# A change to a kernel

A Trainium2 kernel in Tile. Each change is traced through the code before it is run; then its result is given, and at the end why.

## The inputs

From the reference program:

~~~python
D_MODEL = 2048
BATCH = 1
SEQ = 256
DEPTH = 1
CTX_LEN = 256
GRID_W = 64
A_HEADS = 8
A_DK = 128
A_DV = 128
A_WIDTH = A_HEADS * A_DK
B_WIDTH = 1024
CONV_W = 3
D_FF = 5632
CHUNK = 64
EPS = 1e-6
REC_COLS = 4 * A_WIDTH
IN_COLS = REC_COLS + A_WIDTH + 3 * B_WIDTH + 2 * D_MODEL
N_META = 16
BLOCK_Q = 128
SB_HEADS = 8
SB_HEAD_DIM = 128
SB_WIDTH = SB_HEADS * SB_HEAD_DIM
DIFF_HEADS = 8
DIFF_QK_DIM = 64
DIFF_V_DIM = 2 * DIFF_QK_DIM
DIFF_QK_WIDTH = DIFF_HEADS * 2 * DIFF_QK_DIM
DIFF_WIDTH = DIFF_HEADS * DIFF_V_DIM
MIX_WIDTH = SB_WIDTH + DIFF_WIDTH
IN_SIZES = (SB_WIDTH, SB_WIDTH, SB_WIDTH, SB_WIDTH,
            DIFF_QK_WIDTH, DIFF_QK_WIDTH, DIFF_WIDTH, DIFF_WIDTH)
IN_WIDTH = 4 * SB_WIDTH + 2 * DIFF_QK_WIDTH + 2 * DIFF_WIDTH
ROPE_THETA = 500000.0
ROT_DIM = DIFF_QK_DIM // 4
RMS_EPS = 1e-6
SUBLN_EPS = 1e-5
_drawn_inputs = setup_inputs
def setup_inputs(seed=0):
    out = dict(first_inputs(seed))
    for name, value in second_inputs(seed + 1).items():
        if name != "x":
            out[name + "_2"] = value
    return out
def setup_inputs(seed=0):
    import zlib
    import numpy as np
    out = dict(_drawn_inputs(seed))
    spreads = {}
    factors = {'ctx': 8.0,
     'c_ctx': 8.0,
     'norm1_g': 6.082,
     'lb_raw': 8.0,
     'a_norm_g': 8.0,
     'norm2_g': 8.0,
     'ffn_db': 8.0,
     'norm_w_2': 3.953,
     'q_norm_w_2': 8.0,
     'k_norm_w_2': 7.693,
     'lambda_q1_2': 4.045,
     'lambda_k1_2': 2.941,
     'subln_w_2': 8.0}
    for name, (base, spread) in spreads.items():
        noise = np.random.default_rng([zlib.crc32(name.encode()), seed]).standard_normal(out[name].shape)
        drawn = base * np.exp(spread * noise) if base else spread * noise
        out[name] = __import__('jax').numpy.asarray(drawn.astype(out[name].dtype))
    for name, factor in factors.items():
        out[name] = (out[name] * factor).astype(out[name].dtype)
    return out
~~~

## The kernel

This version passes the check below. Parts that the changes do not touch are left out, as marked.

~~~python
import numpy as np
import concourse.bass as bass
import concourse.tile as tile
from concourse import mybir
F32 = mybir.dt.float32
F32R = mybir.dt.float32r
I32 = mybir.dt.int32
AF = mybir.ActivationFunctionType
ALU = mybir.AluOpType
D = 2048
NT = 256
FF = 5632
META = 16
TA = META + NT
EPS = 1e-6
LEVELS = (1, 2, 4, 8, 16, 32, 64)
# ... lines 17 to 24 stand in the diff
    c[:, C_ID:C_ID + 128] = np.eye(128)
    c[:, C_TRI:C_TRI + 128] = -(p[:, None] >= p[None, :]).astype(np.float32)
    c[0::32, C_S1:C_S1 + 128] = 1.0
    c[0::32, C_S2:C_S2 + 64] = 1.0
# ... lines 29 to 43 stand in the diff
            lv[:, i] = np.eye(128)
        else:
            lv[:, i] = (p[:, None] // (2 * m) == p[None, :] // (2 * m)) & (p[:, None] // m != p[None, :] // m)
    inv = (np.float32(500000.0) ** (-np.arange(0, 16, 2, dtype=np.float32) / np.float32(16))).astype(np.float32)
    ang = (np.arange(TA, dtype=np.float32)[:, None] * inv[None, :]).astype(np.float32).astype(np.float64)
# ... lines 49 to 57 stand in the diff
        self.tc, self.nc, self.I, self.out = tc, nc, I, out
        self.dbg = dbg or (lambda *a: None)
        self.stop = stop
        self.bg = []
        self.late = None
        self.late_every = 2
        self.n_pump = 0
# ... lines 65 to 70 left out
    def t4(self, shape=(128, 4, 256), dt=F32, nm="t4_"):
        return self.p4.tile(list(shape), dt, tag="t4", name=self.nm(nm))
    def t2(self, shape=(128, 512), dt=F32, nm="t2_"):
        return self.p2.tile(list(shape), dt, tag="t2", name=self.nm(nm))
    def s1(self, shape, nm="s1_"):
        return self.ps1.tile(list(shape), F32, tag="s1", name=self.nm(nm))
    def bank(self, shape=(128, 512), nm="ps"):
        return self.pp.tile(list(shape), F32, tag="bank", name=self.nm(nm))
# ... lines 79 to 83 left out
        for _ in range(n):
# ... lines 85 to 90 left out
    def drain(self):
        while self.bg:
            self.pump()
    def blocks(self, W, r0, nkt, c0):
        nc = self.nc
        for kb in range(0, nkt, 2):
            raw = self.pw.tile([128, 2, 512], F32, tag="raw", bufs=self.n_raw, name=self.nm("raw"))
            nc.sync.dma_start(
                out=raw,
                in_=W[r0 + kb * 128:r0 + kb * 128 + 256, c0:c0 + 512].rearrange("(k p) f -> p k f", p=128),
            )
            hi = self.pw.tile([128, 2, 512], F32R, tag="whi", name=self.nm("whi"))
            lo = self.pw.tile([128, 2, 512], F32R, tag="wlo", name=self.nm("wlo"))
            nc.scalar.activation(out=hi, in_=raw, func=AF.Copy)
            nc.vector.tensor_tensor(out=lo, in0=raw, in1=hi.bitcast(F32), op=ALU.subtract)
            yield kb, hi, lo
    def gemm_ft(self, W, r0, nkt, c0, srcs, n_pump=1):
        g = self.gemm_steps(W, r0, nkt, c0, srcs)
        regs = next(g)
        for _ in g:
            self.pump(n_pump)
        return regs
    def gemm_steps(self, W, r0, nkt, c0, srcs):
        nc = self.nc
        ntot = sum(s[2] for s in srcs)
        if ntot == 256:
            banks = [self.bank((128, 2, 256)) for _ in range(2)]
            regs = [banks[j // 2][:, j % 2, :] for j in range(4)]
        else:
            banks = [self.bank() for _ in range(4)]
            regs = [b[:, 0:ntot] for b in banks]
        yield regs
        for kt, hi, lo in self.blocks(W, r0, nkt, c0):
            for j in range(4):
                for k in range(2):
                    wh = hi[:, k, j * 128:(j + 1) * 128]
                    wl = lo[:, k, j * 128:(j + 1) * 128]
                    first = kt + k == 0
                    last = kt + k == nkt - 1
                    ops = []
                    off = 0
                    for ah, al, n in srcs:
                        o = regs[j][:, off:off + n]
                        ops += [(o, wh, ah(kt + k)), (o, wh, al(kt + k)), (o, wl, ah(kt + k))]
                        off += n
                    ops.sort(key=lambda z: z[1] is wl)
                    fresh = first and (ntot != 256 or j % 2 == 0)
                    for i, (o, w, a) in enumerate(ops):
                        nc.tensor.matmul(
                            o, lhsT=w, rhs=a, start=(fresh and i == 0),
                            stop=(last and i == len(ops) - 1), skip_group_check=True,
                        )
            yield
    def gemm_tf(self, W, r0, nkt, c0, srcs, n_pump=1):
        nc = self.nc
        banks = [self.bank() for _ in srcs]
        for kt, hi, lo in self.blocks(W, r0, nkt, c0):
# ... lines 148 to 156 left out
    def split(self, x, hi, lo):
        self.nc.scalar.activation(out=hi, in_=x, func=AF.Copy)
        self.nc.vector.tensor_tensor(out=lo, in0=x, in1=hi.bitcast(F32), op=ALU.subtract)
    def src(self, his, los, a=0, b=256):
        return (lambda k: his[k // 4][:, k % 4, a:b]), (lambda k: los[k // 4][:, k % 4, a:b])
    def mat(self, o, l, r, start=True, stop=True):
        self.nc.tensor.matmul(o, lhsT=l, rhs=r, start=start, stop=stop, skip_group_check=True)
# ... lines 164 to 177 left out
        ps = self.bank((128, w))
        for j, sq in enumerate(sqs):
# ... lines 180 to 183 left out
    def spread(self, r, j, sel, ps=None):
        if ps is None:
            ps = self.bank((128, r.shape[1]))
        self.mat(ps, self.cst[32 * j:32 * j + 32, sel:sel + 128], r[32 * j:32 * j + 32, :])
        return ps
    def eps_ap(self, eps, parts):
        i = {1e-6: 0, 1e-5: 1, 1.0: 2}[eps]
        return self.eps[0:parts, i:i + 1]
# ... lines 192 to 215 left out
    def vectors(self):
        nc, I = self.nc, self.I
        self.cst = self.pc.tile([128, C_N], F32, name="cst")
        nc.sync.dma_start(out=self.cst, in_=I["k_const"])
        self.ident = self.cst[:, C_ID:C_ID + 128]
# ... lines 221 to 223 left out
        self.ones = self.pc.tile([128, 128], F32, name="ones")
# ... lines 225 to 242 left out
        sg = self.t2((128, 32), nm="sg")
# ... lines 244 to 252 left out
        def more():
# ... lines 254 to 291 left out
            nc.vector.tensor_scalar(
                out=self.lam, in0=self.lam, scalar1=0.8 - 0.6, scalar2=None, op0=ALU.add
            )
            self.sub8 = self.pc.tile([128, 1], F32, name="sub8")
# ... lines 296 to 299 left out
    def mod_block(self, c0):
        nc = self.nc
        W = self.I["w_mod"][0]
        acc = self.bank()
        for kb in range(8):
            raw = self.t4((128, 2, 512), nm="em")
            nc.sync.dma_start(
                out=raw, in_=W[kb * 256:kb * 256 + 256, c0:c0 + 512].rearrange("(k p) f -> p k f", p=128)
            )
            for j in range(2):
                i = 2 * (kb % 2) + j
                self.mat(acc[32 * i:32 * i + 32, :], self.cstat[:, 2 * kb + j, :], raw[:, j, :],
# ... lines 312 to 321 stand in the diff
        return t
    def norm1(self):
        nc, I, v = self.nc, self.I, self.vec
        tok = {}
        for si, ap in enumerate((I["x"][0], I["ctx"][0])):
            for i in range(2):
                for h in range(2):
                    tok[si, i, h] = self.load_rows(ap, i, h)
        ps_sc = self.mod_block(D)
        ssq = self.s1((128, 4, 2))
        for si in range(2):
            for i in range(2):
                for h in range(2):
                    junk = self.t4((128, 1024))
                    nc.scalar.activation(
                        out=junk, in_=tok[si, i, h], func=AF.Square,
                        accum_out=ssq[:, 2 * si + i, h:h + 1],
# ... lines 339 to 344 left out
        for si in range(2):
            for i in range(2):
                for h in range(2):
                    nc.vector.tensor_scalar(
                        out=tok[si, i, h], in0=tok[si, i, h],
                        scalar1=rstd[:, 2 * si + i:2 * si + i + 1], scalar2=None, op0=ALU.mult,
                    )
        for si in range(2):
            for g in range(4):
                xn[si, g] = self.t4()
                for b in range(2):
                    ps = self.bank((128, 2, 256))
                    for k in range(2):
                        f = 4 * g + 2 * b + k
                        for i in range(2):
                            nc.tensor.transpose(
                                ps[:, k, i * 128:(i + 1) * 128],
                                tok[si, i, f // 8][:, (f % 8) * 128:(f % 8 + 1) * 128], self.ident,
                            )
                    if si:
                        nc.vector.tensor_copy(xn[si, g][:, 2 * b:2 * b + 2, :], ps)
# ... lines 366 to 375 stand in the diff
            k0 = 4 * g
            A = self.s1((128, 4, 2))
            Bv = self.s1((128, 4, 2))
            def col(c):
                return v[:, c:c + 4].rearrange("p (k o) -> p k o", o=1).to_broadcast([128, 4, 2])
            nc.vector.tensor_tensor(out=A, in0=ps_sc, in1=col(V_BMOD + 16 + k0), op=ALU.add)
            nc.vector.tensor_scalar(out=A, in0=A, scalar1=1.0, scalar2=None, op0=ALU.add)
            nc.vector.tensor_tensor(out=A, in0=A, in1=col(V_N1 + k0), op=ALU.mult)
            ps_sh = self.mod_block(g * 512)
            nc.vector.tensor_tensor(out=Bv, in0=ps_sh, in1=col(V_BMOD + k0), op=ALU.add)
            for si in range(2):
                hf = xn[si, g]
                hi, lo = self.t4(dt=F32R), self.t4(dt=F32R)
                for k in range(4):
                    nc.vector.tensor_scalar(
                        out=hf[:, k, :], in0=hf[:, k, :], scalar1=A[:, k, si:si + 1],
                        scalar2=Bv[:, k, si:si + 1], op0=ALU.mult, op1=ALU.add,
                    )
# ... lines 394 to 404 stand in the diff
        nc, v = self.nc, self.vec
        W = self.I["w_mod"][0]
        self.mod = self.pc.tile([128, 64], F32, name="mod")
        def load(b, kb):
            raw = self.t4((128, 2, 512), nm="lm")
            nc.gpsimd.dma_start(
                out=raw, in_=W[kb * 256:kb * 256 + 256, 2 * D + b * 512:2 * D + b * 512 + 512].rearrange(
                    "(k p) f -> p k f", p=128)
# ... lines 413 to 425 stand in the diff
            eng = nc.gpsimd
            for kb in range(8):
                raw = nxt
                if (b, kb) != (15, 7):
                    nxt = load(b + (kb + 1) // 8, (kb + 1) % 8)
                for j in range(2):
                    s = self.silc[:, 0, 2 * kb + j:2 * kb + j + 1]
                    if kb == 0 and j == 0:
                        eng.tensor_scalar(out=acc, in0=raw[:, j, :], scalar1=s, scalar2=1.0, op0=ALU.mult, op1=ALU.mult)
                    else:
                        eng.tensor_scalar(out=raw[:, j, :], in0=raw[:, j, :], scalar1=s, scalar2=1.0,
                                          op0=ALU.mult, op1=ALU.mult)
                        eng.tensor_tensor(out=acc, in0=acc, in1=raw[:, j, :], op=ALU.add)
# ... lines 439 to 441 left out
            prev = acc
# ... lines 443 to 445 left out
    def scan(self, out, x):
        self.nc.vector.tensor_tensor_scan(
            out=out, data0=self.segm, data1=x, initial=0.0, op0=ALU.mult, op1=ALU.add
        )
    def recurrent(self):
        nc, I = self.nc, self.I
        W = I["w_in"][0]
        ax, ac = self.act(0), self.act(1)
        both = [ax + (256,), ac + (256,)]
        self.lvl = self.t4((128, 7, 128))
        nc.scalar.dma_start(out=self.lvl.rearrange("p a b -> p (a b)"), in_=I["k_level"])
        self.on = {}
        self.st = {}
        toks = [(lambda k, si=si, i=i: self.act(si)[0](k)[:, i * 128:(i + 1) * 128],
                 lambda k, si=si, i=i: self.act(si)[1](k)[:, i * 128:(i + 1) * 128])
                for si in range(2) for i in range(2)]
        self.late = self.late_mod()
        self.late_every = 1
# ... lines 464 to 482 stand in the diff
                    for si in range(2):
                        vt[si] = self.t4((128, 2, 512))
                        for i in range(2):
                            b = banks[2 * si + i]
                            if i:
                                nc.vector.tensor_copy(vt[si][:, i, :], b)
                            else:
# ... lines 490 to 498 stand in the diff
            self.drain()
    def silu_q(self, regs):
        nc = self.nc
        q, sg = self.t4(), self.t4()
        for j in range(4):
            nc.scalar.activation(out=sg[:, j, :], in_=regs[j], func=AF.Sigmoid)
            nc.vector.tensor_tensor(out=q[:, j, :], in0=regs[j], in1=sg[:, j, :], op=ALU.mult)
        return q
    def gates(self, g, d, p, sg):
        nc = self.nc
        k, lf = self.t2((128, 2, 256)), self.t2((128, 2, 256))
        for i in range(2):
            h = 8 * d + 4 * g + 2 * p + i
            s = sg[:, 2 * p + i, :]
            nc.vector.tensor_scalar(out=k[:, i, :], in0=s, scalar1=self.noml[:, h:h + 1],
                                    scalar2=self.oml[:, h:h + 1], op0=ALU.mult, op1=ALU.add)
            nc.scalar.activation(out=lf[:, i, :], in_=s, func=AF.Ln, scale=self.oml[:, h:h + 1],
                                 bias=self.lb[:, h:h + 1])
        return k, lf
    def ctx_state(self, g, d, sg, vt):
        nc = self.nc
        S = self.t2((128, 4, 128), nm="S")
        self.st[g, d] = S
        for p in range(2):
# ... lines 523 to 525 left out
            C = self.t2()
# ... lines 527 to 530 left out
            if d == 0:
                tot = self.s1((128, 2))
                nc.vector.tensor_tensor(out=tot, in0=Ch[:, :, 127], in1=Ch[:, :, 255], op=ALU.add)
                for h in range(2):
                    nc.scalar.activation(out=dec[:, h, 0:128], in_=Ch[:, h, 0:128], func=AF.Exp,
                                         scale=-1.0, bias=tot[:, h:h + 1])
                    nc.scalar.activation(out=dec[:, h, 128:256], in_=Ch[:, h, 128:256], func=AF.Exp,
                                         scale=-1.0, bias=Ch[:, h, 255:256])
            else:
                X = self.t2((128, 2, 256))
                nc.vector.tensor_tensor(out=X.rearrange("p h t -> p (h t)"), in0=C, in1=lfp, op=ALU.subtract)
                nc.scalar.activation(out=dec[:, :, 0:128], in_=X[:, :, 0:128], func=AF.Exp)
                for h in range(2):
                    nc.scalar.activation(out=dec[:, h, 128:256], in_=X[:, h, 128:256], func=AF.Exp,
                                         bias=Ch[:, h, 127:128])
# ... lines 546 to 565 left out
        on = self.on[g] = self.t4()
# ... lines 567 to 697 left out
    def rest(self):
        nc, v = self.nc, self.vec
        W = self.I["w_in"][0]
        self.late_every = 2
        ax = [self.act(0) + (256,)]
        tt, stt = nc.vector.tensor_tensor, nc.vector.scalar_tensor_tensor
        yb = []
        for g in range(2):
            regs = self.gemm_ft(W, 0, 16, 6144 + 512 * g, ax)
# ... lines 707 to 709 left out
            regs = self.gemm_ft(W, 0, 16, 7168 + 512 * g, ax)
# ... lines 711 to 722 left out
            regs = self.gemm_ft(W, 0, 16, 5120 + 512 * g, ax)
            for j in range(4):
                tt(out=cv[:, j, :], in0=regs[j], in1=cv[:, j, :], op=ALU.mult)
            hi, lo = self.t4(dt=F32R), self.t4(dt=F32R)
# ... lines 727 to 730 left out
        def gate(c0):
            regs = self.gemm_ft(W, 0, 16, c0, ax)
            sg = self.t4()
# ... lines 734 to 737 left out
        for n in range(4):
            sg, _ = gate(10240 + 512 * n)
            regs = self.gemm_ft(self.I["w_pb"][0], 0, 8, 512 * n, ayb)
# ... lines 741 to 743 left out
        self.drain()
        ya = []
        for g in range(2):
            sg, regs = gate(4096 + 512 * g)
# ... lines 748 to 751 left out
            hi, lo = self.t4(dt=F32R), self.t4(dt=F32R)
            self.split(sg, hi, lo)
            ya.append((hi, lo))
            self.dbg(f"ya_{g}", sg)
        aya = [self.src([a[0] for a in ya], [a[1] for a in ya]) + (256,)]
        self.xT = [self.t4() for _ in range(4)]
        self.bg.append(self.reload_x())
        mg = []
        for n in range(4):
            sg, _ = gate(8192 + 512 * n)
            regs = self.gemm_ft(self.I["w_pa"][0], 0, 8, 512 * n, aya)
            for j in range(4):
                tt(out=sg[:, j, :], in0=regs[j], in1=sg[:, j, :], op=ALU.mult)
            nc.gpsimd.tensor_tensor(out=sg, in0=sg, in1=mb[n], op=ALU.add)
            hi, lo = self.t4(dt=F32R), self.t4(dt=F32R)
            self.split(sg, hi, lo)
            mg.append((hi, lo))
            self.dbg(f"mg_{n}", sg)
        amg = [self.src([a[0] for a in mg], [a[1] for a in mg]) + (256,)]
# ... lines 771 to 786 stand in the diff
        for h in range(2):
            t = [self.load_rows(self.I["x"][0], i, h) for i in range(2)]
            yield
            for b in range(4):
                ps = self.bank((128, 2, 256))
                for k in range(2):
                    for i in range(2):
                        f = 2 * b + k
                        nc.tensor.transpose(ps[:, k, i * 128:(i + 1) * 128], t[i][:, f * 128:(f + 1) * 128], self.ident)
                k0 = (2 * b) % 4
                nc.scalar.activation(out=self.xT[2 * h + b // 2][:, k0:k0 + 2, :], in_=ps, func=AF.Copy)
                yield
    def sumsq(self, pn, x, first, last):
        nc = self.nc
        n = x.shape[2]
        sq = self.t4((128, 4, n))
        nc.scalar.activation(out=sq, in_=x, func=AF.Square)
        t = self.t2((128, 2, n)) if 2 * n <= 512 else self.t4((128, 2, n))
        nc.vector.tensor_tensor(out=t, in0=sq[:, 0:2, :], in1=sq[:, 2:4, :], op=ALU.add)
        nc.vector.tensor_tensor(out=t[:, 0, :], in0=t[:, 0, :], in1=t[:, 1, :], op=ALU.add)
        yield
        yield
        self.mat(pn, self.ones, t[:, 0, :], start=first, stop=last)
        yield
    def ffn(self):
        nc, v = self.nc, self.vec
# ... lines 813 to 832 stand in the diff
        def g4(x):
            return x.rearrange("p (a b) -> p a b", b=64)
        def wt(t, f):
            return v[:, V_DW + 44 * t + f:V_DW + 44 * t + f + 1]
        def conv(n, acc, pads, bb, hi, lo):
            def tap(j, t):
# ... lines 839 to 841 left out
            a = g4(acc[:, j, :])
            for t in taps:
                b = self.t2((128, 4, 64), nm="cb")
                nc.gpsimd.tensor_scalar(out=b, in0=tap(j, t), scalar1=wt(t, 4 * n + j), scalar2=1.0,
                                        op0=ALU.mult, op1=ALU.mult)
                nc.gpsimd.tensor_tensor(out=a, in0=a, in1=b, op=ALU.add)
            for j in range(3):
                a = g4(acc[:, j, :])
# ... lines 850 to 854 left out
            sg = self.t4()
# ... lines 856 to 865 left out
        def up(n):
            W = self.I["w_up"][0]
            regs = self.gemm_ft(W, 0, 16, 512 * n, ah)
            acc = self.t4()
            pads = []
            for j in range(4):
# ... lines 872 to 877 left out
                nc.scalar.activation(out=g4(acc[:, j, :]), in_=g4(regs[j]), func=AF.Identity,
                                     scale=wt(4, f), bias=v[:, V_DB + f:V_DB + f + 1])
                pads.append(pad)
            bb = self.t4()
            hi, lo = self.t4(dt=F32R), self.t4(dt=F32R)
            regs = self.gemm_ft(W, 0, 16, FF + 512 * n, ah, n_pump=2)
# ... lines 884 to 887 left out
        def down(n0, ys, last):
# ... lines 889 to 894 left out
            for n in range(4):
                regs = self.gemm_ft(self.I["w_down"][0], n0 * 512, 4 * len(ys), 512 * n, ay, n_pump=3)
                x = self.xT[n]
                for j in range(4):
                    k = 48 + 4 * n + j
                    stt(out=x[:, j, :], in0=regs[j], scalar=self.mod[:, k:k + 1], in1=x[:, j, :],
                        op0=ALU.mult, op1=ALU.add)
                if last:
                    last(n, x)
        down(0, [up(n) for n in range(4)], None)
        down(4, [up(n) for n in range(4, 8)], None)
        self.second_start(lambda fn: down(8, [up(n) for n in range(8, 11)], fn))
    def second_start(self, down):
        nc, v = self.nc, self.vec
        self.fw = self.pc.tile([128, 16], F32, name="fw")
# ... lines 910 to 916 stand in the diff
            xg = self.t4()
            hf = self.t4()
            for j in range(4):
                k = 4 * n + j
                nc.vector.tensor_scalar(out=xg[:, j, :], in0=x[:, j, :], scalar1=v[:, V_FG + k:V_FG + k + 1],
                                        scalar2=None, op0=ALU.mult)
                nc.scalar.activation(out=hf[:, j, :], in_=x[:, j, :], func=AF.Identity, scale=self.fw[:, k:k + 1])
            hi, lo = self.u[n]
            self.split(hf, hi[:, :, META:TA], lo[:, :, META:TA])
            self.bg.append(self.sumsq(pn, x, n == 0, n == 3))
            self.bg.append(self.sumsq(pm, xg, n == 0, n == 3))
            self.xf.append(xg)
            self.dbg(f"x2_{n}", x)
        down(fin)
        self.xT = None
        self.r1 = self.pc.tile([128, 256], F32, name="r1")
        self.rq = self.pc.tile([128, NT], F32, name="rq")
        def factors():
            r1 = self.r1
            self.rsqrt_mean(r1, pn, D, EPS)
            yield
            t = self.t2((128, 256))
            nc.vector.tensor_tensor(out=t, in0=r1, in1=r1, op=ALU.mult)
            nc.vector.tensor_tensor(out=t, in0=pm, in1=t, op=ALU.mult)
            t2 = self.t2((128, 256))
            self.rsqrt_mean(t2, t, D, EPS)
            yield
            rx = self.rr[:, META:TA]
            nc.vector.tensor_tensor(out=rx, in0=t2, in1=r1, op=ALU.mult)
            nc.vector.tensor_scalar(out=self.rq, in0=rx, scalar1=1.0 / float(np.sqrt(128.0)), scalar2=None,
                                    op0=ALU.mult)
            yield
        self.bg.append(factors())
        if self.stop == "ffn":
            self.drain()
# ... lines 952 to 961 stand in the diff
            mt = self.s1((128, 8, META))
# ... lines 963 to 976 stand in the diff
        rx = self.rr[:, META:TA]
        tt, stt = nc.vector.tensor_tensor, nc.vector.scalar_tensor_tensor
        his, los = [a[0] for a in self.u], [a[1] for a in self.u]
        sx = [self.src(his, los, META, TA) + (NT,)]
        sa = [self.src(his, los, 0, TA) + (TA,)]
        self.nones = self.pc.tile([128, 128], F32, name="nones")
        nc.gpsimd.memset(self.nones, -1.0)
        self.rope = self.t4((128, 2, TA))
        nc.scalar.dma_start(out=self.rope.rearrange("p a t -> p (a t)"), in_=I["k_rope"])
        rq = self.rq
        def proj(c0, srcs, n, scale, first=False):
            regs = self.gemm_ft(W, 0, 16, c0, srcs, n_pump=2)
            if first:
                self.drain()
            o = self.t4((128, 4, n))
            for j in range(4):
                tt(out=o[:, j, :], in0=regs[j], in1=scale, op=ALU.mult)
            return o
        def values(c0):
            o = proj(c0, sa, TA, self.rr)
            vx, vm = self.t4((128, 2, 512)), self.t2((META, 512))
# ... lines 998 to 1007 left out
        so, do = {}, {}
# ... lines 1009 to 1026 left out
        for s, c0 in ((0, 3072), (1, 7168)):
            for g in range(2):
                z = proj(c0 + 512 * g, sx, NT, rx)
                sg = self.t4()
                nc.scalar.activation(out=sg, in_=z, func=AF.Sigmoid)
                if s == 1 and g == 1:
                    self.drain()
# ... lines 1034 to 1038 left out
                hi, lo = self.t4(dt=F32R), self.t4(dt=F32R)
# ... lines 1040 to 1042 left out
        self.drain()
# ... lines 1044 to 1052 left out
    def residual(self):
        nc = self.nc
        ps = self.bank((128, 2, 128))
# ... lines 1056 to 1059 left out
        for n in range(4):
            for i in range(2):
                ps = self.bank()
                for j in range(4):
                    nc.tensor.transpose(
                        ps[:, j * 128:(j + 1) * 128], self.xf[n][:, j, i * 128:(i + 1) * 128], self.ident
                    )
                nc.scalar.activation(out=self.xft[2 * i + n // 2][:, (n % 2) * 512:(n % 2) * 512 + 512], in_=ps,
                                     func=AF.Identity, scale=rc[:, i:i + 1])
                yield
        for i in range(4):
            self.dbg(f"xft_{i}", self.xft[i])
    def stick(self, g, q, k, vv, so):
        nc = self.nc
        vx, vm = vv
        tri = self.cst[:, C_TRI:C_TRI + 128]
        def strict(x):
# ... lines 1077 to 1132 stand in the diff
    def qk_norm(self, x, wcol, t0):
        nc = self.nc
        n = x.shape[2]
        w = self.vec[:, wcol:wcol + 1]
        sq = self.t4((128, 4, n))
        nc.scalar.activation(out=sq, in_=x, func=AF.Square)
        yield
        yield
        r = self.rsqrt_rows([sq[:, j, :] for j in range(4)], self.cst[:, C_BD:C_BD + 32], 64, EPS)
        yield
# ... lines 1143 to 1162 stand in the diff
        vx, vm = vv
        N0, N1 = META + 128, TA
# ... lines 1165 to 1175 stand in the diff
                    nc.gpsimd.affine_select(out=b, in_=b, pattern=[[-1, 128]], compare_op=ALU.is_ge, fill=-1e30,
                                            base=0, channel_multiplier=1)
            yield
            mx, sm = self.s1((128, 2, 2)), self.s1((128, 2, 2))
            cut = (slice(0, N0), slice(N0, N0 + N1))
            for i in range(2):
                nc.vector.tensor_reduce(out=mx[:, i, :], in_=s[:, :, cut[i]], axis=mybir.AxisListType.X, op=ALU.max)
            nc.vector.tensor_scalar(out=mx, in0=mx, scalar1=-scale, scalar2=None, op0=ALU.mult)
            yield
            for i in range(2):
                for c in range(2):
                    nc.scalar.activation(out=s[:, c, cut[i]], in_=s[:, c, cut[i]], func=AF.Exp, scale=scale,
                                         bias=mx[:, i, c:c + 1], accum_out=sm[:, i, c:c + 1])
# ... lines 1189 to 1215 left out
        sq = self.t4()
# ... lines 1217 to 1249 left out
~~~

## The check

Each version is built for the chip and then run in the instruction-level simulator with its race detector on. The run must end, and the outputs must be finite and agree with the reference within bounds. A version can fail by a data race, a semaphore race, a deadlock, NaN or inf, wrong values, a read of memory that it has not written, or a refusal by the build. The simulator fills memory that was never written with NaN and refuses most reads of bytes that still belong to an earlier tile. Tile gives a tile its slot at its first write; tiles of one tag take their slots in the order in which the code first writes them, while other ready work may be reordered; a deadlock over slots is found when the kernel is built.

## Change 1, to the kernel above

~~~diff
--- before.py
+++ after.py
@@ -17,8 +17,8 @@
 V_C, V_CC, V_BMOD, V_N1, V_N2, V_FG, V_NW2, V_LB, V_SC = 0, 16, 32, 128, 144, 160, 176, 192, 224
 V_AN, V_SUB, V_QN, V_KN, V_LAM, V_DB, V_DW = 248, 249, 250, 251, 252, 256, 300
 V_N = V_DW + 396
-C_ID, C_TRI, C_S1, C_S2, C_PERM, C_BD, C_SEL = 0, 128, 256, 384, 512, 640, 672
-C_N = 674
+C_ID, C_TRI, C_S1, C_S2, C_BD = 0, 128, 256, 384, 512
+C_N = 544
 def _constants():
     p = np.arange(128)
     c = np.zeros((128, C_N), np.float32)
@@ -29,15 +29,6 @@
     c[16::32, C_S2 + 64:C_S2 + 128] = 1.0
     c[:64, C_BD:C_BD + 16] = 1.0
     c[64:, C_BD + 16:C_BD + 32] = 1.0
-    perm = np.zeros((128, 128), np.float32)
-    for b in (0, 64):
-        for i in range(8):
-            perm[b + 8 + i, b + i] = -1.0
-            perm[b + i, b + 8 + i] = 1.0
-    c[:, C_PERM:C_PERM + 128] = perm
-    for j in range(4):
-        c[32 * j, C_SEL] = 1.0
-        c[32 * j + 1, C_SEL + 1] = 1.0
     lv = np.zeros((128, len(LEVELS), 128), np.float32)
     for i, m in enumerate((0,) + LEVELS[:-1]):
         if m == 0:
@@ -49,9 +40,9 @@
     cs = np.zeros((128, 2, TA), np.float32)
     cs[:, 0] = 1.0
     for b in (0, 64):
-        for half in (0, 8):
+        for half, sign in ((0, -1.0), (8, 1.0)):
             cs[b + half:b + half + 8, 0] = np.cos(ang).T
-            cs[b + half:b + half + 8, 1] = np.sin(ang).T
+            cs[b + half:b + half + 8, 1] = sign * np.sin(ang).T
     return {"k_const": c, "k_level": lv.reshape(128, -1), "k_rope": cs.reshape(128, -1)}
 class Build:
     def __init__(self, tc, nc, I, out, dbg=None, stop=None):
@@ -312,10 +303,13 @@
                          start=(kb < 2), stop=(kb >= 6))
         ms = self.t2()
         nc.vector.tensor_copy(ms, acc)
-        ps = self.bank((128, 4, 2))
+        ps = self.bank((128, 4, 128))
         for s in range(4):
-            self.mat(ps[:, s, :], ms[:, s * 128:(s + 1) * 128], self.cst[:, C_SEL:C_SEL + 2])
-        return ps
+            nc.tensor.transpose(ps[:, s, :], ms[:, s * 128:(s + 1) * 128], self.ident)
+        out = self.s1((128, 4, 2))
+        nc.vector.tensor_reduce(out=out, in_=ps.rearrange("p s (j c) -> p s c j", c=32)[:, :, 0:2, :],
+                                axis=mybir.AxisListType.X, op=ALU.add)
+        return out
     def load_rows(self, ap, i, h):
         t = self.t4((128, 1024))
         self.nc.sync.dma_start(out=t, in_=ap[i * 128:(i + 1) * 128, h * 1024:(h + 1) * 1024])
@@ -366,10 +360,7 @@
                     else:
                         nc.scalar.activation(out=xn[si, g][:, 2 * b:2 * b + 2, :], in_=ps, func=AF.Copy)
         self.h = {}
-        W = I["w_in"][0]
-        ax, ac = self.act(0) + (256,), self.act(1) + (256,)
-        early = [self.gemm_steps(W, 0, 16, 1024, [ax, ac]), self.gemm_steps(W, 0, 16, 0, [ax])]
-        self.early = [next(e) for e in early]
+        self.early = {}
         for g in range(4):
             if g:
                 ps_sc = self.mod_block(D + g * 512)
@@ -394,11 +385,35 @@
                 self.split(hf, hi, lo)
                 self.h[si, g] = (hi, lo)
                 self.dbg(f"h{si}_{g}", hf)
-            for e in early:
-                next(e)
-                next(e)
+            for d, grp in ((0, 0), (1, 0)):
+                self.early_step(d, grp, g)
             if g == 0:
                 self.more_vectors()
+    def early_step(self, d, grp, g):
+        nc = self.nc
+        if g == 0:
+            self.early[d, grp] = [self.t4(), self.t4()]
+        ws = list(self.blocks(self.I["w_in"][0], g * 512, 4, 1024 + 1024 * d + 512 * grp))
+        for j in range(4):
+            ps = self.bank()
+            for b, hi, lo in ws:
+                for k in range(2):
+                    wh, wl = hi[:, k, j * 128:(j + 1) * 128], lo[:, k, j * 128:(j + 1) * 128]
+                    first, last = b + k == 0, b + k == 3
+                    for si in range(2):
+                        ah, al = self.h[si, g]
+                        ah, al = ah[:, b + k, :], al[:, b + k, :]
+                        o = ps[:, si * 256:(si + 1) * 256]
+                        self.mat(o, wh, ah, start=(first and si == 0), stop=False)
+                        self.mat(o, wh, al, start=False, stop=False)
+                        self.mat(o, wl, ah, start=False, stop=last)
+            for si in range(2):
+                e = self.early[d, grp][si][:, j, :]
+                o = ps[:, si * 256:(si + 1) * 256]
+                if g == 0:
+                    nc.scalar.activation(out=e, in_=o, func=AF.Copy)
+                else:
+                    nc.vector.tensor_tensor(out=e, in0=o, in1=e, op=ALU.add)
     def act(self, si):
         return (lambda k: self.h[si, k // 4][0][:, k % 4, :]), (lambda k: self.h[si, k // 4][1][:, k % 4, :])
     def late_mod(self):
@@ -413,13 +428,12 @@
             )
             return raw
         def total(b, acc):
-            ps = self.bank((128, 4, 2))
+            ps = self.bank((128, 4, 128))
             for s in range(4):
-                self.mat(ps[:, s, :], acc[:, s * 128:(s + 1) * 128], self.ones[:, 0:2])
-            nc.vector.tensor_tensor(
-                out=self.mod[:, 4 * b:4 * b + 4], in0=ps[:, :, 0],
-                in1=v[:, V_BMOD + 32 + 4 * b:V_BMOD + 36 + 4 * b], op=ALU.add,
-            )
+                nc.tensor.transpose(ps[:, s, :], acc[:, s * 128:(s + 1) * 128], self.ident)
+            m = self.mod[:, 4 * b:4 * b + 4]
+            nc.vector.tensor_reduce(out=m, in_=ps, axis=mybir.AxisListType.X, op=ALU.add)
+            nc.vector.tensor_tensor(out=m, in0=m, in1=v[:, V_BMOD + 32 + 4 * b:V_BMOD + 36 + 4 * b], op=ALU.add)
         nxt = load(0, 0)
         for b in range(16):
             acc = self.t2()
@@ -464,19 +478,19 @@
         for g in range(2):
             sg = {}
             vt = None
-            if g == 0:
-                q = self.silu_q(self.early[1])
             for d in range(2):
-                if g == 0 and d == 0:
-                    regs = self.early[0]
+                if (d, g) in self.early:
+                    for si in range(2):
+                        sg[d, si] = self.early[d, g][si]
+                        nc.scalar.activation(out=sg[d, si], in_=sg[d, si], func=AF.Sigmoid)
                 else:
                     regs = self.gemm_ft(W, 0, 16, 1024 + 1024 * d + 512 * g, both, n_pump=5)
-                for si in range(2):
-                    sg[d, si] = self.t4()
-                    for j in range(4):
-                        nc.scalar.activation(
-                            out=sg[d, si][:, j, :], in_=regs[j][:, si * 256:(si + 1) * 256], func=AF.Sigmoid
-                        )
+                    for si in range(2):
+                        sg[d, si] = self.t4()
+                        for j in range(4):
+                            nc.scalar.activation(
+                                out=sg[d, si][:, j, :], in_=regs[j][:, si * 256:(si + 1) * 256], func=AF.Sigmoid
+                            )
                 if d == 0:
                     banks = self.gemm_tf(W, 0, 16, 3072 + 512 * g, toks, n_pump=5)
                     vt = {}
@@ -490,9 +504,8 @@
                                 nc.scalar.activation(out=vt[si][:, i, :], in_=b, func=AF.Copy)
                         self.dbg(f"v{si}_{g}", vt[si])
                 self.bg.append(self.ctx_state(g, d, sg[d, 1], vt[1]))
-            if g:
-                regs = self.gemm_ft(W, 0, 16, 512 * g, [ax + (256,)], n_pump=5)
-                q = self.silu_q(regs)
+            regs = self.gemm_ft(W, 0, 16, 512 * g, [ax + (256,)], n_pump=5)
+            q = self.silu_q(regs)
             self.dbg(f"q_{g}", q)
             self.bg.append(self.hgrn(g, q, sg[0, 0], sg[1, 0], vt[0]))
         if self.stop == "rec":
@@ -771,16 +784,26 @@
         self.drain()
         while self.late is not None:
             self.pump()
+        self.A2 = self.pc.tile([128, 16], F32, name="A2")
+        nc.vector.tensor_scalar(out=self.A2, in0=self.mod[:, 32:48], scalar1=1.0, scalar2=None, op0=ALU.add)
+        nc.vector.tensor_tensor(out=self.A2, in0=self.A2, in1=v[:, V_N2:V_N2 + 16], op=ALU.mult)
         pn = self.bank((128, 256))
         for n in range(4):
             regs = self.gemm_ft(self.I["w_o"][0], 0, 16, 512 * n, amg)
             x1 = self.xT[n]
+            if n == 3:
+                self.drain()
+                nc.scalar.preload_act_table_set("natural_log_exp_and_others")
+                sq = self.t4()
             for j in range(4):
                 stt(out=x1[:, j, :], in0=regs[j], scalar=self.mod[:, 4 * n + j:4 * n + j + 1], in1=x1[:, j, :],
                     op0=ALU.mult, op1=ALU.add)
-            self.bg.append(self.sumsq(pn, x1, n == 0, n == 3))
+                if n == 3:
+                    nc.scalar.activation(out=sq[:, j, :], in_=x1[:, j, :], func=AF.Square)
+                    self.mat(pn, self.ones, sq[:, j, :], start=False, stop=(j == 3))
+            if n < 3:
+                self.bg.append(self.sumsq(pn, x1, n == 0, False))
             self.dbg(f"x1_{n}", x1)
-        self.drain()
         self.pn = pn
     def reload_x(self):
         nc = self.nc
@@ -813,20 +836,19 @@
         stt = nc.vector.scalar_tensor_tensor
         r = self.t2((128, 256))
         self.rsqrt_mean(r, self.pn, D, EPS)
-        A = self.pc.tile([128, 16], F32, name="A2")
-        nc.vector.tensor_scalar(out=A, in0=self.mod[:, 32:48], scalar1=1.0, scalar2=None, op0=ALU.add)
-        nc.vector.tensor_tensor(out=A, in0=A, in1=v[:, V_N2:V_N2 + 16], op=ALU.mult)
         hs = []
         for n in range(4):
             hf = self.t4()
+            hi, lo = self.t4(dt=F32R), self.t4(dt=F32R)
             for j in range(4):
                 k = 4 * n + j
-                stt(out=hf[:, j, :], in0=self.xT[n][:, j, :], scalar=A[:, k:k + 1], in1=r, op0=ALU.mult, op1=ALU.mult)
-                nc.scalar.activation(out=hf[:, j, :], in_=hf[:, j, :], func=AF.Identity, bias=self.mod[:, 16 + k:17 + k])
-            hi, lo = self.t4(dt=F32R), self.t4(dt=F32R)
-            self.split(hf, hi, lo)
+                sh = self.mod[:, 16 + k:17 + k]
+                stt(out=hf[:, j, :], in0=self.xT[n][:, j, :], scalar=self.A2[:, k:k + 1], in1=r,
+                    op0=ALU.mult, op1=ALU.mult)
+                nc.scalar.activation(out=hi[:, j, :], in_=hf[:, j, :], func=AF.Identity, bias=sh)
+                stt(out=lo[:, j, :], in0=hf[:, j, :], scalar=sh, in1=hi[:, j, :].bitcast(F32),
+                    op0=ALU.add, op1=ALU.subtract)
             hs.append((hi, lo))
-            self.dbg(f"h2_{n}", hf)
         ah = [self.src([a[0] for a in hs], [a[1] for a in hs]) + (256,)]
         ys = []
         pn = pm = None
@@ -910,7 +932,7 @@
         nc.vector.tensor_tensor(out=self.fw, in0=v[:, V_FG:V_FG + 16], in1=v[:, V_NW2:V_NW2 + 16], op=ALU.mult)
         self.u = [(self.t4((128, 4, TA), F32R), self.t4((128, 4, TA), F32R)) for _ in range(4)]
         self.rr = self.pc.tile([128, TA], F32, name="rr")
-        self.meta()
+        self.bg.append(self.meta())
         pn, pm = self.bank((128, 256)), self.bank((128, 256))
         self.xf = []
         def fin(n, x):
@@ -952,10 +974,11 @@
         self.dbg("rr", self.rr)
     def meta(self):
         nc, v = self.nc, self.vec
-        pn = self.bank((128, META))
+        sums = self.s1((128, 2, META))
         for h in range(2):
             t = self.t4((16, 1024))
-            nc.sync.dma_start(out=t, in_=self.I["meta_2"][:, h * 1024:(h + 1) * 1024])
+            nc.gpsimd.dma_start(out=t, in_=self.I["meta_2"][:, h * 1024:(h + 1) * 1024])
+            yield
             ps = self.bank((128, 8, META))
             for f in range(8):
                 nc.tensor.transpose(ps[:, f, :], t[:, f * 128:(f + 1) * 128], self.ident[0:16, 0:16])
@@ -963,14 +986,21 @@
             nc.vector.tensor_copy(mt, ps)
             sq = self.s1((128, 8, META))
             nc.scalar.activation(out=sq, in_=ps, func=AF.Square)
-            for f in range(8):
-                self.mat(pn, self.ones, sq[:, f, :], start=(h == 0 and f == 0), stop=(h == 1 and f == 7))
+            nc.vector.tensor_reduce(out=sums[:, h, :], in_=sq.rearrange("p k t -> p t k"),
+                                    axis=mybir.AxisListType.X, op=ALU.add)
+            yield
             w = v[:, V_NW2 + 8 * h:V_NW2 + 8 * h + 8].rearrange("p (k o) -> p k o", o=1)
             nc.vector.tensor_tensor(out=mt, in0=mt, in1=w.to_broadcast([128, 8, META]), op=ALU.mult)
             for g in range(2):
                 hi, lo = self.u[2 * h + g]
                 self.split(mt[:, 4 * g:4 * g + 4, :], hi[:, :, 0:META], lo[:, :, 0:META])
+            yield
+        pn = self.bank((128, META))
+        for h in range(2):
+            self.mat(pn, self.ones, sums[:, h, :], start=(h == 0), stop=(h == 1))
+        yield
         self.rsqrt_mean(self.rr[:, 0:META], pn, D, EPS)
+        yield
     def second(self):
         nc, I, v = self.nc, self.I, self.vec
         W = I["w_in_2"][0]
@@ -1077,56 +1107,74 @@
             b = x.rearrange("p (a t) -> p a t", t=128)[:, 0:3:2, :]
             nc.gpsimd.affine_select(out=b, in_=b, pattern=[[0, 2], [1, 128]], compare_op=ALU.is_ge, fill=0.0,
                                     base=-1, channel_multiplier=-1)
+        zm = self.bank((128, NT))
+        for j in range(4):
+            self.mat(zm[32 * j:32 * j + 32, :], k[:, j, 0:32], q[:, j, :], start=True, stop=False)
+        vm4 = self.t2((128, 128))
+        for j in range(4):
+            nc.gpsimd.dma_start(out=vm4[32 * j:32 * j + META, :], in_=vm[:, j * 128:(j + 1) * 128])
+        yield
+        am, spm = self.t2((128, NT)), self.t2((128, NT))
+        nc.scalar.activation(out=am, in_=zm, func=AF.Abs)
+        nc.scalar.activation(out=am, in_=am, func=AF.Exp, scale=-1.0)
+        av = []
         for p in range(2):
             heads = (2 * p, 2 * p + 1)
             zx = [self.bank((128, 384)) for _ in heads]
-            zm = self.bank((META, 2, NT))
             for i, j in enumerate(heads):
                 qh, kh = q[:, j, :], k[:, j, :]
                 self.mat(zx[i][:, 0:256], kh[:, META:META + 128], qh, start=True, stop=False)
                 self.mat(zx[i][:, 256:384], kh[:, META + 128:TA], qh[:, 128:256], start=False, stop=False)
-                self.mat(zm[:, i, :], kh[:, 0:META], qh, start=(i == 0), stop=False)
             yield
             ab, sp = self.t4((128, 2, 384)), self.t4((128, 2, 384))
-            am, spm = self.t2((META, 2, NT)), self.t2((META, 2, NT))
             for i in range(2):
                 nc.scalar.activation(out=ab[:, i, :], in_=zx[i], func=AF.Abs)
-            nc.scalar.activation(out=am, in_=zm, func=AF.Abs)
-            for x in (ab, am):
-                nc.scalar.activation(out=x, in_=x, func=AF.Exp, scale=-1.0)
-            yield
-            for x in (ab, am):
-                nc.scalar.activation(out=x, in_=x, func=AF.Ln, bias=self.eps_ap(1.0, x.shape[0]))
+            nc.scalar.activation(out=ab, in_=ab, func=AF.Exp, scale=-1.0)
+            yield
+            nc.scalar.activation(out=ab, in_=ab, func=AF.Ln, bias=self.eps_ap(1.0, 128))
             for i in range(2):
                 nc.vector.scalar_tensor_tensor(out=sp[:, i, :], in0=zx[i], scalar=0.0, in1=ab[:, i, :],
                                                op0=ALU.max, op1=ALU.add)
                 strict(sp[:, i, :])
-            nc.vector.scalar_tensor_tensor(out=spm, in0=zm, scalar=0.0, in1=am, op0=ALU.max, op1=ALU.add)
-            yield
-            yield
-            for i in range(2):
+            if p == 0:
+                nc.scalar.activation(out=am, in_=am, func=AF.Ln, bias=self.eps_ap(1.0, 128))
+                nc.vector.scalar_tensor_tensor(out=spm, in0=zm, scalar=0.0, in1=am, op0=ALU.max, op1=ALU.add)
+            yield
+            yield
+            for i, j in enumerate(heads):
                 s = sp[:, i, :]
+                m = slice(32 * j, 32 * j + 32)
                 self.mat(zx[i][:, 0:256], tri, s[:, 0:256], start=False, stop=False)
                 self.mat(zx[i][:, 128:256], self.nones, s[:, 256:384], start=False, stop=False)
                 self.mat(zx[i][:, 256:384], tri, s[:, 256:384], start=False, stop=True)
-                self.mat(zm[:, i, :], tri[0:META, 0:META], spm[:, i, :], start=False, stop=False)
-                self.mat(zm[:, i, :], self.nones[:, 0:META], s[:, 0:256], start=False, stop=False)
-                self.mat(zm[:, i, 128:256], self.nones[:, 0:META], s[:, 256:384], start=False, stop=(i == 1))
+            for i, j in enumerate(heads):
+                s = sp[:, i, :]
+                m = slice(32 * j, 32 * j + 32)
+                k16 = slice(32 * j, 32 * j + META)
+                self.mat(zm[m, :], tri[k16, m], spm[k16, :], start=False, stop=False)
+                self.mat(zm[m, :], self.nones[:, 0:32], s[:, 0:256], start=False, stop=False)
+                self.mat(zm[m, 128:256], self.nones[:, 0:32], s[:, 256:384], start=False, stop=True)
             yield
             a = self.t4((128, 2, 384))
-            am = self.t2((META, 2, NT))
+            av.append(a)
             for i in range(2):
                 nc.scalar.activation(out=a[:, i, :], in_=zx[i], func=AF.Exp)
                 strict(a[:, i, :])
-            nc.scalar.activation(out=am, in_=zm, func=AF.Exp)
-            yield
-            yield
+            yield
+        for j in range(4):
+            m = slice(32 * j, 32 * j + META)
+            nc.scalar.activation(out=am[m, :], in_=zm[m, :], func=AF.Exp)
+        yield
+        for p in range(2):
             o = self.bank((128, 2, NT))
-            for i, j in enumerate(heads):
+            a = av[p]
+            for i in range(2):
+                j = 2 * p + i
                 c = slice(j * 128, (j + 1) * 128)
+                m = slice(32 * j, 32 * j + META)
                 self.mat(o[:, i, :], vx[:, 0, c], a[:, i, 0:256], start=(i == 0), stop=False)
                 self.mat(o[:, i, 128:256], vx[:, 1, c], a[:, i, 256:384], start=False, stop=False)
-                self.mat(o[:, i, :], vm[:, c], am[:, i, :], start=False, stop=True)
+                self.mat(o[:, i, :], vm4[m, :], am[m, :], start=False, stop=True)
             nc.scalar.activation(out=so[:, 2 * p:2 * p + 2, :], in_=o, func=AF.Copy)
             yield
         self.dbg(f"so_{g}", so)
@@ -1143,20 +1191,27 @@
         yield
         yield
         yield
-        for j in range(5):
-            if j < 4:
-                ps = self.spread(r, j, C_S2)
-                nc.vector.scalar_tensor_tensor(out=x[:, j, :], in0=x[:, j, :], scalar=w, in1=ps,
-                                               op0=ALU.mult, op1=ALU.mult)
-            if j:
-                xj = x[:, j - 1, :]
-                ps = self.bank((128, n))
-                self.mat(ps, self.cst[:, C_PERM:C_PERM + 128], xj)
-                rs = self.t2((128, n))
-                nc.gpsimd.tensor_tensor(out=xj, in0=xj, in1=self.rope[:, 0, t0:t0 + n], op=ALU.mult)
-                nc.vector.tensor_tensor(out=rs, in0=ps, in1=self.rope[:, 1, t0:t0 + n], op=ALU.mult)
-                yield
-                nc.vector.tensor_tensor(out=xj, in0=xj, in1=rs, op=ALU.add)
+        rot = self.t4((128, 4, n))
+        nc.gpsimd.memset(rot, 0.0)
+        for j in range(4):
+            ps = self.spread(r, j, C_S2)
+            nc.vector.scalar_tensor_tensor(out=x[:, j, :], in0=x[:, j, :], scalar=w, in1=ps,
+                                           op0=ALU.mult, op1=ALU.mult)
+            yield
+        for b in (0, 64):
+            nc.gpsimd.dma_start(out=rot[b:b + 8], in_=x[b + 8:b + 16])
+            nc.gpsimd.dma_start(out=rot[b + 8:b + 16], in_=x[b:b + 8])
+        for i in range(2):
+            h = slice(2 * i, 2 * i + 2)
+            def tab(a):
+                return self.rope[:, a:a + 1, t0:t0 + n].to_broadcast([128, 2, n])
+            nc.vector.tensor_tensor(out=rot[:, h, :], in0=rot[:, h, :], in1=tab(1), op=ALU.mult)
+            nc.gpsimd.tensor_tensor(out=x[:, h, :], in0=x[:, h, :], in1=tab(0), op=ALU.mult)
+            yield
+        yield
+        for i in range(2):
+            h = slice(2 * i, 2 * i + 2)
+            nc.vector.tensor_tensor(out=x[:, h, :], in0=x[:, h, :], in1=rot[:, h, :], op=ALU.add)
             yield
     def diff(self, g, q, k, vv, do):
         nc = self.nc
@@ -1165,11 +1220,13 @@
         scale = 1.0 / 8.0
         for j in range(4):
             s = self.t4((128, 2, N0 + N1))
-            for c in range(2):
-                r = slice(64 * c, 64 * c + 64)
-                ps = self.bank((128, N0 + N1))
-                self.mat(ps[:, 0:N0], q[r, j, 0:128], k[r, j, 0:N0], start=True, stop=False)
-                self.mat(ps[:, N0:N0 + N1], q[r, j, 128:256], k[r, j, :], start=False, stop=True)
+            pc = [self.bank((128, N0 + N1)) for _ in range(2)]
+            half = [slice(64 * c, 64 * c + 64) for c in range(2)]
+            for c, r in enumerate(half):
+                self.mat(pc[c][:, 0:N0], q[r, j, 0:128], k[r, j, 0:N0], start=True, stop=False)
+            for c, r in enumerate(half):
+                self.mat(pc[c][:, N0:N0 + N1], q[r, j, 128:256], k[r, j, :], start=False, stop=True)
+            for c, ps in enumerate(pc):
                 nc.scalar.activation(out=s[:, c, :], in_=ps, func=AF.Copy)
                 for a in (META, N0 + N0):
                     b = s[:, c, a:a + 128]
~~~

### Trace

1. Hunks in order.
- Constants: `C_PERM`, `C_SEL` removed, `C_BD` 512, `C_N` 544, sign folded into the sine table.
- `mod_block`, `total`: four transposes into a (128,4,128) bank, then `tensor_reduce`; `mod_block` returns an `s1` tile.
- `norm1`, `early_step`, `recurrent`: SBUF accumulators in four `t4` tiles, `list(self.blocks(...))` on tags raw/whi/wlo, one bank per j; q gemm for both g.
- `rest`: `A2` moved, last sum of squares inline into `pn`, table preload, final drain removed.
- `ffn`: split fused per j.
- `meta`: now a background generator; writes `u[..][:, :, 0:META]`, `rr[:, 0:META]`, `sums`.
- `stick`: one `zm` bank over four quadrants, `vm4` by DMA, shared `am`, `spm`, list `av`.
- `qk_norm`: rotation by SBUF-to-SBUF DMA into `rot`.
- `diff`: two banks `pc`, matmuls interleaved.

2. `mod_block`. `ms` is all 128×512, written from `acc` quadrants i=0..3. After the transpose `ps[p,s,32j+c]=ms[32j+c,128s+p]`; the view `p s c j` with c in 0:2, summed over j, gives rows 0,32,64,96 and 1,33,65,97: the removed selector's sums. The bank is 512 fp32, 2048 bytes. `total` sums all 128 rows, equal to the product with `ones`. Both agree with the old values.

3. `early_step`. With nkt=4, `blocks` yields kb=0 and 2, rows g·512..g·512+511. `b + k` runs 0..3 and indexes `h[si,g][:, b+k, :]`. Columns 1024+1024d for grp 0 match `recurrent`. `start=(first and si == 0)` clears the bank once; si=1's first matmul finds clear bits and overwrites. In the order written, both whi/wlo pairs are live across j=0..3: j=1 rereads block 0 after j=0 reads block 2. To keep the written order, that takes `pw` bufs of at least 2; the pool definition is left out. Keys (0,0),(1,0) are looked up as `(d, g)`, correct for g=0. Two more `t4` tiles than before are held early; the count is left out.

4. `rest`. `A2` reads `mod[:, 32:48]` after `while self.late is not None`. `pn`: sumsq n=0 has start=True, n=1,2 add; `self.drain()` at n==3 emits them before the four `start=False` matmuls on `sq[:, j, :]`. The order of accumulation holds. In `ffn`, hi=round(hf+sh), lo=(hf+sh)−hi: the same split.

5. `meta`. Its steps are pumped in the `up` gemms that `down(fin)` runs first, and `proj(..., first=True)` drains before `scale` is read. Are the `u` meta columns written before the first `sa` gemm? `meta` enters `bg` before `down(fin)`, whose `up` and `down` gemms pump dozens of times, so it ends there. `sums[:, h, :]` is written for both h before the `pn` matmuls. `u` is first written in order 0..3 by `meta` or `fin`; no reads precede.

6. `stick`, `zm`. Each `zm[32j:32j+32]` matmul has start=True with M=32. The Trainium skill, PSUM — Partial Sum Buffer, limits the clearing to the quadrants written, so four groups coexist. All 128×256 are written, so `am` and `spm` are finite everywhere; rows 16..31 of each quadrant hold token scores, never consumed. `tri[k16, m]` is a diagonal block, −(r≥c) for local r<16: correct for c<16, zero for c≥16. `vm4[m]` and `am[m]` use only the 16 written rows.

7. Row tiles into `zm`. The same page warns that two TensorE writes from different row tiles into one bank × quadrant collide, and Tile gives them queue order only. For j=0: `mat(zm[0:32], tri[0:16,0:32], spm[0:16])` sits at row tile 0, then two full-K `nones` matmuls in quadrant 0. For j=1 the row tile is 32, but the output is quadrant 1. Different row tiles land on different quadrants here; a full-K matmul overlaps every row group. The suspicion is weak for `zm`.

8. Row tiles into `o`. `o` is one bank (128,2,256), every matmul M=128, all four quadrants. p=0: i=0 ends with `vm4[0:16]`, row tile 0, into `o[:,0,:]`; i=1 ends with `vm4[32:48]`, row tile 32, into `o[:,1,:]`. p=1: row tiles 64 and 96. Before the change both used `vm[:, c]` at partition 0, one row tile. Now two different row tiles write the same bank and quadrants. Between them stand two full-K matmuls (`vx[:,0,c]`, `vx[:,1,c]`). The Trainium skill, TensorE: Matmul & The Clock Gate, states matmuls start and end in program order, with overlap across distinct row groups; the full-K pair occupies all rows and separates the two. No semaphore orders them, though. A collision is possible if the detector ignores the intervening matmuls; the row-32 matmul directly after a full-K write to the same bank is a change of row tile with nothing but queue order between.

9. `am` reuse. The final `Exp` on `am[m]` follows the `spm` read of `am`, tracked by Tile. Row starts 0,32,64,96 match for input and output. `av` keeps two `t4` tiles to the end: a[0] is live while p=1 takes ab, sp, a. Banks: `zm` plus two `zx`, as before, with `zm` held longer.

10. `qk_norm`. `rot` is zeroed in full, then rows b..b+7 get x[b+8..], rows b+8..b+15 get x[b..]. Old: out[b+i]=−x[b+8+i]·sin, out[b+8+i]=x[b+i]·sin. New table: −sin on half 0, +sin on half 8; elsewhere 0·0. The DMAs read `x` after the scaling and before the GpSimd cosine multiply, dependencies Tile tracks. Both fp32, no cast; partitions only through dim 0. `x` must be SBUF: it comes from `proj`'s `t4`. The inputs of the Vector and GpSimd multiplies and adds all start at partition 0.

11. `diff`. Row tiles 0 and 64 write `pc[0]` and `pc[1]`, separate banks of 416 fp32. Each group's start=True touches its own bank. No sharing.

12. Weighing. Values trace correctly in every hunk. Open points: row tiles 32, 64, 96 writing `o` and `zm` beside full-K matmuls (step 8), slot pressure on `t4` and `pw` with unseen counts (deadlock), and the preload call's acceptance. None is certain on the printed lines. The riskiest access is `mat(o[:, i, :], vm4[m, :], am[m, :])`, separated from the other small row tile by `mat(o[:, i, :], vx[:, 0, c], ...)`. Forecast: a pass, with a PSUM bank conflict the first alternative.

Verdict before the run: it passes the check (chance of passing: 57 in 100).

### Result

The version failed with a data race.

~~~text
PsumBankConflict: PSUM bank conflict (core 0): PE WRITE(ps2780_22120) and the earlier PE WRITE(ps2780_22120) both use PSUM bank 6, partitions 0-31, and nothing orders them: the earlier instruction is PE instruction #14727 and engine PE is only synchronized with PE instructions through #14676. PSUM collision: two Tensor Engine matmuls from different row tiles (stationary operands at SBUF partitions 0 and 32, tiling mode 32x128) write the same PSUM bank quadrant (partitions 0-127 and 0-127) without ordering. The PE array runs different row tiles of one tiling mode concurrently; on trn2 this is NRT error 1004 (PSUM_COLLISION) at 4 or more fp32 columns per matmul and silently wrong sums at 1-2 columns.
Prior Instruction I-22123 :  PE Matmult wait:S[Activation_49]>=1106 out=[dt.float32@ps2780_22120_set:[[512, 128], [1, 256]]] in=[dt.float32@t2_2747_21834_set:[[256, 16], [1, 256]], dt.float32@t2_2746_21829_set:[[128, 16], [1, 128]]] start_tensor_calc=False stop_tensor_calc=True tile_size=(32, 128) tile_position=(0, 0) 
Current Instruction I-22126 :  PE Matmult wait:S[Activation_49]>=1107 out=[dt.float32@ps2780_22120_set+256:[[512, 128], [1, 256]]] in=[dt.float32@t2_2747_21834_set+8192:[[256, 16], [1, 256]], dt.float32@t2_2746_21829_set+4096:[[128, 16], [1, 128]]] start_tensor_calc=False stop_tensor_calc=True tile_size=(32, 128) tile_position=(32, 0)  update:S[PE_49]++1
~~~

## Trying a fix

Step 8 found it: I-22123 is head 0's `vm4[m, :]` matmul at partition 0, I-22126 head 1's at partition 32. Both write every quadrant of `o`, bank 6, with PE synchronized only through #14676. Each head needs its own bank; `zm` puts each small row tile in its own quadrant.

~~~diff
--- before.py
+++ after.py
@@ -1167,5 +1167,4 @@
         yield
         for p in range(2):
-            o = self.bank((128, 2, NT))
             a = av[p]
             for i in range(2):
@@ -1173,8 +1172,9 @@
                 c = slice(j * 128, (j + 1) * 128)
                 m = slice(32 * j, 32 * j + META)
-                self.mat(o[:, i, :], vx[:, 0, c], a[:, i, 0:256], start=(i == 0), stop=False)
-                self.mat(o[:, i, 128:256], vx[:, 1, c], a[:, i, 256:384], start=False, stop=False)
-                self.mat(o[:, i, :], vm4[m, :], am[m, :], start=False, stop=True)
-            nc.scalar.activation(out=so[:, 2 * p:2 * p + 2, :], in_=o, func=AF.Copy)
+                o = self.bank((128, NT))
+                self.mat(o, vx[:, 0, c], a[:, i, 0:256], start=True, stop=False)
+                self.mat(o[:, 128:256], vx[:, 1, c], a[:, i, 256:384], start=False, stop=False)
+                self.mat(o, vm4[m, :], am[m, :], start=False, stop=True)
+                nc.scalar.activation(out=so[:, j, :], in_=o, func=AF.Copy)
             yield
         self.dbg(f"so_{g}", so)
~~~

Each `o` now sees one small row tile, and its slot can pass on only after the copy into `so[:, j, :]` has read the finished sums. Every bank is filled and copied before the next `yield`, so no bank is newly held across a step, and the sums are unchanged. The remaining risk is a fault in the later `diff`, residual or left-out lines that the first race hid; a pass is likelier. Chance of passing: 77 in 100.

The patched version passed the check.

The passing run confirms that the two heads' small row tiles sharing `o` was the only fault the check found; the patched version was not run on a chip. The patch cures it by giving each head its own bank, and the next user of a slot waits for the copy out. It gives up only the shared bank and its single copy per pair; every part of the change stays. The printed code shows no other bank in which two row tiles of one tiling mode write one quadrant.

## Why change 1 failed

The rule that decides the case is in the Trainium skill, PSUM — Partial Sum Buffer: different row tiles may not write one bank × quadrant together, and software must synchronise them. Tile does not do so here: it leaves two TensorE writes to one bank in queue order only. Before the change both heads read `vm[:, c]` and `am[:, i, :]` at partition 0, one row tile.

Such a collision harms a chip (error 1004). Whether two full-K matmuls in between keep this pair apart on silicon was not run.

The trace in hindsight. Step 8 found the right pair, then excused it: "the full-K pair occupies all rows and separates the two". It took program-order completion for synchronisation, though it noted "No semaphore orders them" and step 7 had cited the rule that queue order is not enough across row tiles. The printed slices `m = slice(32 * j, 32 * j + META)` on a shared `o` were sufficient. Step 12 repeated the excuse, calling the access "separated from the other small row tile", and forecast a pass.

Step 8's last worry, a row-32 matmul right after a full-K write, is not what the message reports: it names two tiles of one tiling mode, and the patched version keeps that sequence. It also keeps the `zm` matmuls, the `t4` and `pw` demand and the preload call. Step 3's "Two more `t4` tiles than before are held early" is a miscount that did not decide the run: the old `early` held only PSUM banks, and `early_step` holds four `t4` tiles, as step 1 says.

To carry over. When a change moves small-K matmul operands to partitions 0, 32, 64, 96, list for each PSUM bank and quadrant the row tiles that write it; two different row tiles of one tiling mode in one bank × quadrant need separate PSUM tiles, a real wait or an explicit drain, and full-K matmuls issued between them are neither.
